# A change to a kernel

A Trainium2 kernel in raw Bass. Each change is traced through the code before it is run; then its result is given, and at the end why.

## The inputs

From the reference program:

~~~python
D_MODEL = 1024
BATCH = 1
SEQ = 512
DEPTH = 2
MIX_WIDTH = 2 * D_MODEL
HEAD_DIM = 64
BLOCK = 128
SWA_HEADS = (MIX_WIDTH // 4) // HEAD_DIM
SWA_KV_HEADS = SWA_HEADS // 4
SWA_WINDOW = 128
FOX_HEADS = (MIX_WIDTH // 4) // HEAD_DIM
SSM_HEAD_DIM = 64
SSM_HEADS = (MIX_WIDTH // 2) // SSM_HEAD_DIM
SSM_GROUPS = 2
SSM_STATE = 128
SSM_CONV = 4
SSM_CHUNK = 128
MEM_TOKENS = 256
MEM_HEADS = 4
MEM_HEAD_DIM = D_MODEL // MEM_HEADS
ROPE_THETA = 10000.0
EPS = 1e-6
NEG_INF = -1e30
SWA_W = SWA_HEADS * HEAD_DIM
SWA_KV_W = SWA_KV_HEADS * HEAD_DIM
FOX_W = FOX_HEADS * HEAD_DIM
SSM_W = SSM_HEADS * SSM_HEAD_DIM
SSM_BC_W = SSM_GROUPS * SSM_STATE
SSM_CONV_W = SSM_W + 2 * SSM_BC_W
IN_SPLITS = (SWA_W, SWA_KV_W, SWA_KV_W, SWA_W,
             FOX_W, FOX_W, FOX_W, FOX_HEADS, FOX_W,
             SSM_W, SSM_CONV_W, SSM_HEADS)
IN_W = SWA_W + 2 * SWA_KV_W + SWA_W + 4 * FOX_W + FOX_HEADS + SSM_W + SSM_CONV_W + SSM_HEADS
GRID_W = 64
CTX_LEN = 256
NA_HEADS = 6
def setup_inputs(seed=0):
    out = dict(first_inputs(seed))
    for name, value in second_inputs(seed + 1).items():
        if name != "x":
            out[name + "_2"] = value
    return out
def setup_inputs(seed=0):
    import zlib
    import numpy as np
    out = dict(_drawn_inputs(seed))
    spreads = {}
    factors = {'swa_sinks': 8.0,
     'ssm_norm_w': 2.934,
     'norm_xq_w': 8.0,
     'norm_mem_w': 8.0,
     'ctx_2': 2.879,
     'na_q_norm_2': 8.0,
     'na_k_norm_2': 8.0,
     'na_rpb_2': 6.704,
     'hg_norm_2': 2.961}
    for name, (base, spread) in spreads.items():
        noise = np.random.default_rng([zlib.crc32(name.encode()), seed]).standard_normal(out[name].shape)
        drawn = base * np.exp(spread * noise) if base else spread * noise
        out[name] = jnp.asarray(drawn.astype(out[name].dtype))
    for name, factor in factors.items():
        out[name] = (out[name] * factor).astype(out[name].dtype)
    return out
~~~

## The kernel

This version passes the check below. Parts that the changes do not touch are left out, as marked.

~~~python
import concourse.bass as bass
from concourse import mybir
from contextlib import ExitStack
import numpy as np
P = 128
D_MODEL, SEQ, DEPTH, MEM, CTX = 1024, 512, 2, 256, 256
KT = D_MODEL // P
ALL = SEQ + CTX
HD = 64
EPS = 1e-6
NEG = -1e30
GRID, NA_COLS, RPB_ROWS = 64, 16, 15
# ... lines 13 to 16 left out
C_IDENT, C_ONES, C_HEADS, C_ROT1, C_ROT2 = 0, 128, 256, 384, 512
# ... lines 18 to 24 left out
N_CONST = C_TOKEN + ALL // P
# ... lines 26 to 35 left out
def build(nc, names, out):
    f32 = mybir.dt.float32
    ALU, ACT, AX = mybir.AluOpType, mybir.ActivationFunctionType, mybir.AxisListType
    T = SEQ
    ctx = ExitStack()
    with ctx:
# ... lines 42 to 51 left out
        const = sb("const", N_CONST)
# ... lines 53 to 57 left out
        cond = sb("cond", 256)
# ... lines 59 to 67 left out
        banks = [ctx.enter_context(nc.psum_tensor(f"bank{i}", [P, 512], f32)) for i in range(6)]
# ... lines 69 to 77 left out
        def sem(name):
            return ctx.enter_context(nc.semaphore(name))
# ... lines 80 to 100 left out
        forget_in = [sem(f"forget_in{n}") for n in range(2)]
        swa_done = sem("swa_done")
        zeros_stored = sem("zeros_stored")
        rows_scaled = sem("rows_scaled")
        rows_added = sem("rows_added")
# ... lines 106 to 111 stand in the diff
        differences_ready = sem("differences_ready")
        key_exp_ready = sem("key_exp_ready")
        level_exp = sem("level_exp")
        scaled_by_pool = sem("scaled_by_pool")
        top_full = sem("top_full")
# ... lines 117 to 124 left out
        full_for_act, full_for_dve = sem("full_for_act"), sem("full_for_dve")
        freed_by_act, freed_by_dve = sem("freed_by_act"), sem("freed_by_dve")
# ... lines 127 to 132 left out
        operand_ready = sem("operand_ready")
# ... lines 134 to 136 left out
        act_input = sem("act_input")
        act_output = sem("act_output")
# ... lines 139 to 176 left out
        class Engine:
            def __init__(self, eng, step):
                self.eng, self.step, self.done, self.awaited = eng, step, {}, {}
            def nth(self, s):
                self.awaited[s.name] = self.awaited.get(s.name, 0) + 1
                return self.awaited[s.name]
# ... lines 183 to 185 left out
            def link(self, ins, s=None, wait=True):
                s = s or self.step
                self.done[s.name] = self.done.get(s.name, 0) + 1
                ins.then_inc(s, 1)
                if wait:
                    self.eng.wait_ge(s, self.done[s.name])
# ... lines 192 to 274 left out
        def _(sp):
# ... lines 276 to 278 left out
            sp.dma_start(const[:, 0:C_LEVEL], names["consts"][:, 0:C_LEVEL]).then_inc(first_consts_in, 16)
# ... lines 280 to 283 left out
            for blk, l, phase in ORDER:
# ... lines 285 to 288 left out
                for n in range(UNITS[phase]):
                    if phase == "na" and n == 6:
# ... lines 291 to 293 left out
                        sp.dma_start(work[:, RPB_AT:RPB_AT + RPB_WIDTH], names["bias"][l]).then_inc(table_in, 16)
                    if unit == RING:
                        sp.dma_start(const[:, C_LEVEL:N_CONST], names["consts"][:, C_LEVEL:N_CONST]).then_inc(rest_in, 16)
# ... lines 297 to 309 left out
            for f in range(KT):
                sp.wait_ge(result_ready, f + 1)
                sp.dma_start(out[f * P:(f + 1) * P, :], x[:, f, 0:T]).then_inc(out_done, 16)
            sp.wait_ge(out_done, 16 * KT)
        def par1(l, at, n=1, rows=slice(0, P)):
            return par[rows, l * N_PAR1 + at:l * N_PAR1 + at + n]
# ... lines 316 to 322 stand in the diff
        prev = h_sb[:, 0:3072].rearrange("p (c n) -> p c n", c=3)
        xs_dec = h_sb[:, 3072:4096].rearrange("p (r n) -> p r n", r=2)
        e_off = h_sb[:, 4096:5120].rearrange("p (r n) -> p r n", r=2)
        diff = h_sb[:, 5120:6144].rearrange("p (r n) -> p r n", r=2)
        m_dec = [prob[:, n * T:(n + 1) * T] for n in range(3)] + [levels_sb[:, 0:T]]
        c_off = [probT[:, n * T:(n + 1) * T] for n in range(3)] + [levels_sb[:, T:2 * T]]
        cbm = cpad[:, 0:1024].rearrange("p (g n) -> p g n", g=2)
        gates = flat(11264, T)
        quarter_sums = flat(12288, ALL)
        acs = flat(11776, T)
        gtmp = flat(12288, T)
        tok = small[:, 0:192]
        w_st, chunk_decay = small[:, 192:256], small[:, 256:320]
        a_neg = small[FD, 320:321]
# ... lines 337 to 346 left out
        SPANS = (slice(0, T), slice(T, ALL))
# ... lines 348 to 490 left out
        def pe_second(pe, me, claim, freed, all_read, mm, weights, project, project_tokens, quarter_squares, add_quarters, attention, unit):
            def project2(b, src, reader="act", fresh=False, parts=range(2)):
# ... lines 493 to 495 left out
                for s in parts:
# ... lines 497 to 502 left out
                    ins.then_inc(full_for_act if reader == "act" else full_for_dve, 1)
            def tokens2(b, src, grid=None):
# ... lines 505 to 507 left out
                for j in range(6):
# ... lines 509 to 514 left out
                    if j in (3, 5):
                        ins.then_inc(full_for_act, 1)
# ... lines 517 to 523 left out
            def tile_ready():
                pe.wait_ge(operand_ready, me.nth(operand_ready))
            def hgrn(l):
                hn = head_norm_at(l)
                def head_sums():
                    pe.wait_ge(squares_ready, me.nth(squares_ready))
                    for s in parts_of(l):
                        claim(6 + s, "act")
                        mm(banks[6 + s][:, 0:(T, CTX)[s]], cst(C_HEADS), hn[:, SPANS[s]], True,
                           True).then_inc(full_for_act, 1)
                def turn_keys(i):
                    pe.wait_ge(key_exp_ready, 6 * l + i + 1)
                    for s in range(2):
# ... lines 537 to 542 left out
                        ins.then_inc(full_for_act, 1)
# ... lines 544 to 576 left out
                def outputs(i, ci, made):
# ... lines 578 to 599 left out
                    if d == 1 and ci == N_CH - 1:
                        ins.then_inc(full_for_act, 1)
# ... lines 602 to 636 left out
            def out2(l, head_sums):
# ... lines 638 to 650 left out
                pe.wait_ge(operand_ready, me.nth(operand_ready))
# ... lines 652 to 664 left out
            def experts(both):
                n_tok = 6 if both else 4
                w = weights()
                for s in range(1 + both):
# ... lines 669 to 675 left out
                    ins.then_inc(full_for_act, 1)
                parts_read = freed["act"]
                def turn_tokens(groups):
                    for n in groups:
# ... lines 680 to 684 left out
                        ins.then_inc(full_for_act, 1)
# ... lines 686 to 692 left out
                pe.wait_ge(operand_ready, me.nth(operand_ready))
# ... lines 694 to 701 left out
                pe.wait_ge(operand_ready, me.nth(operand_ready))
# ... lines 703 to 709 left out
                def slot_tokens():
                    pe.wait_ge(one_hot_ready, me.nth(one_hot_ready))
# ... lines 712 to 718 left out
                def turn_rows():
                    at["rows"] = at.get("rows", 0) + 1
                    for n in range(2 * (2 + both)):
# ... lines 722 to 728 left out
                        ins.then_inc(full_for_act, 1)
                    return freed["act"]
                def transpose_one_hots(q):
                    for n in [*(n for n, _ in spread_of(both, q)), *[2] * both]:
# ... lines 733 to 736 left out
                        ins.then_inc(full_for_act, 1)
# ... lines 738 to 747 left out
                def expert_pass(what, operand, rounds, reader, between=None):
                    base = first_bank[what]
                    groups = slot_groups(both)
                    for r in range(rounds):
                        w = []
                        for g, (bank, wide, members) in enumerate(groups):
# ... lines 754 to 766 left out
                            if r == rounds - 1:
                                ins.then_inc(full_for_act if reader == "act" else full_for_dve, 1)
# ... lines 769 to 781 left out
                def transpose_hidden():
                    for n, (m, _, _) in enumerate(slot_groups(both)):
                        pe.wait_ge(operand_ready, me.nth(operand_ready))
# ... lines 785 to 788 left out
                        ins.then_inc(full_for_act, 1)
# ... lines 790 to 845 left out
            def second_layer(l):
                norms()
                def head_sum(n):
                    pe.wait_ge(squares_ready, me.nth(squares_ready))
                    for s in head_parts(l, n):
                        claim(4 + s, "act")
                        mm(banks[4 + s][:, 0:(T, CTX)[s]], cst(C_HEADS), head_sq[n][:, SPANS[s]], True,
                           True).then_inc(full_for_act, 1)
                def rotation(n):
                    pe.wait_ge(head_ready, me.nth(head_ready))
# ... lines 856 to 886 left out
                pe.wait_ge(operand_ready, me.nth(operand_ready))
# ... lines 888 to 901 left out
        def act_second(act, me, A, bank_full, evacuate, squares, quarters, deviations, logs, attention):
            def await_input():
                act.wait_ge(act_input, me.nth(act_input))
            def norms(l, shift, both=True, fresh=True):
# ... lines 906 to 917 left out
                for s in range(1 + both):
                    for k in range(KT):
# ... lines 920 to 924 left out
                        else:
                            me.link(A(o, o, ACT.Identity, bias=modc(l, shift, k, s)), operand_ready, wait=False)
# ... lines 927 to 934 left out
            def gate_logs(d):
# ... lines 936 to 944 left out
                me.link(A(e, e, ACT.Ln, bias=1.0), act_output, wait=False)
            def gate_keys(d):
                for n in range(3):
# ... lines 948 to 951 left out
                    me.link(A(e, e, ACT.Ln, bias=1.0), act_output, wait=False)
            def difference(i):
                if i == 0:
                    await_input()
                else:
                    act.wait_ge(differences_ready, me.nth(differences_ready))
            def key_exponentials(i):
# ... lines 959 to 961 left out
                for c in range(N_CH):
                    cs = slice(c * P, (c + 1) * P)
                    me.link(A(k_exp[:, cs], keys_log[:, cs], ACT.Exp, bias=ends[:, c:c + 1], scale=-1.0),
                            key_exp_ready if c == N_CH - 1 else None, wait=False)
            def key_tile(l, i):
                p, d = PASSES[i]
                w = slice(0, width(l))
                me.link(A(key_tiles[i % 2][:, w], hg_z[:, 3 * d + p, w], ACT.Exp), wait=False)
# ... lines 970 to 980 left out
            def hgrn(l):
                w, hn = slice(0, width(l)), head_norm_at(l)
                def pair_out():
                    bank_full()
                    for s in parts_of(l):
                        me.link(A(acc_o[:, SPANS[s]], banks[4 + s][:, 0:(T, CTX)[s]], ACT.Copy), freed_by_act,
                                wait=s == parts_of(l)[-1])
                    me.link(A(hn[:, w], acc_o[:, w], ACT.Square), squares_ready, wait=False)
# ... lines 989 to 998 left out
                def top_out(i, ci):
# ... lines 1000 to 1005 left out
                    for n, (_, m, early, late) in enumerate(blocks):
                        rows, cols = slice(early, early + m), slice(late, late + m)
# ... lines 1008 to 1035 left out
            def experts(both):
# ... lines 1037 to 1077 left out
                def down_out(q, half):
                    cols = slice(half * 512, half * 512 + 512)
# ... lines 1080 to 1097 left out
            def second_layer(l):
                logs()
                norms(l, 0, True, l == 0)
                def head_deviations(n):
                    w = slice(0, width(l) if n < 3 else ALL)
                    for s in head_parts(l, n):
                        bank_full()
                        me.link(A(head_sq[n][:, SPANS[s]], banks[4 + s][:, 0:(T, CTX)[s]], ACT.Ln, scale=1.0 / HD,
                                  bias=EPS), freed_by_act, wait=SPANS[s].stop == w.stop)
                    me.link(A(head_sq[n][:, w], head_sq[n][:, w], ACT.Exp, scale=-0.5), root_ready, wait=False)
                for n in range(9):
# ... lines 1109 to 1119 left out
                    if n < 4:
                        for k in (2 * n, 2 * n + 1):
                            me.link(A(by_rows(h_columns[:, k, :]), by_column(h[:, k, 0:T]), ACT.Copy),
                                    operand_ready if k == KT - 1 else None, wait=False)
# ... lines 1124 to 1156 left out
        def dve_second(dve, me, V, bank_full, await_, norm, attention):
            at = {}
            def modulated(which, both=True):
                for s in range(1 + both):
                    await_(root_ready)
                    for k in range(KT):
                        c = (which * KT + k) * 2 + s
                        me.link(V.scalar_tensor_tensor(out=h[:, k, SPANS[s]], in0=x[:, k, SPANS[s]],
                                                       scalar=mod_a[:, c:c + 1], in1=rstd[:, SPANS[s]], op0=ALU.mult,
                                                       op1=ALU.mult), act_input, wait=k == KT - 1)
# ... lines 1167 to 1176 left out
            def conv(l):
                z, at = conv_in, (1, T + 3)
                me.link(V.memset(z, 0.0))
                for n in range(6):
                    for s in parts_of(l):
                        bank = banks[7][:, 0:(T, CTX)[s]]
                        zz = z[:, at[s]:at[s] + (T, CTX)[s]]
                        await_(conv_full)
# ... lines 1185 to 1200 left out
            def head_norms(l):
                def head_norm(n):
                    await_(root_ready)
# ... lines 1204 to 1231 left out
            def gates(l):
# ... lines 1233 to 1237 left out
                await_(act_output)
# ... lines 1239 to 1246 left out
                for d in range(2):
                    if d:
                        await_(act_output)
# ... lines 1250 to 1254 left out
                    me.link(V.tensor_tensor(z, b[:, :, :], z, ALU.subtract), wait=False)
                    for n in range(3):
                        me.link(V.tensor_scalar(hg_tmp[(3 * d + n) % 4], b[:, n, :], lb[:, 3 * d + n:3 * d + n + 1], None,
                                                ALU.subtract), act_input, wait=False)
                    for n in range(3):
                        t = b[:, n, :]
                        await_(act_output)
# ... lines 1262 to 1270 left out
            def hgrn(l):
# ... lines 1272 to 1274 left out
                def level(i, n):
                    await_(act_output)
                    me.link(late_queries(V, l, i, n), scaled_ready if n == 6 else None, wait=False)
                def queries(i):
                    await_(act_output)
                    v = q_exp(l, i)[:, w]
                    me.link(V.tensor_tensor(v, v, hg_q[:, PASSES[i][0], w], ALU.mult), wait=False)
                def normed(p):
                    await_(root_ready)
# ... lines 1284 to 1288 left out
                for n in range(7):
                    me.link(level_difference(V, l, 0, n), act_input, wait=False)
# ... lines 1291 to 1293 left out
                for i, (p, d) in enumerate(PASSES):
                    if i < 2:
                        await_(sums_zeroed)
# ... lines 1297 to 1332 left out
            def choose(both):
# ... lines 1334 to 1341 left out
                await_(act_output)
# ... lines 1343 to 1382 left out
            def experts(l, both):
# ... lines 1384 to 1387 left out
                await_(one_hot_read)
# ... lines 1389 to 1399 left out
                for q in range(N_QUADS):
# ... lines 1401 to 1404 left out
                    for m, _, _ in slot_groups(both):
                        await_(act_output)
# ... lines 1407 to 1413 left out
                    if q + 1 < N_QUADS:
                        await_(one_hot_read)
# ... lines 1416 to 1454 left out
        def _(pool):
# ... lines 1456 to 1462 left out
            pool.wait_ge(zeros_stored, 16 * CHUNKS)
# ... lines 1464 to 1527 left out
        def _(pe):
# ... lines 1529 to 1533 left out
            full_sem = {"act": full_for_act, "dve": full_for_dve}
# ... lines 1535 to 1545 left out
            def mm(o, a, b, first, last):
                return nc.tensor.matmul(o, a, b, start=first, stop=last, skip_group_check=True)
            def weights(kt=KT):
                n = unit[0]
                unit[0] += 1
                slot, use, _ = places[n]
                pe.wait_ge(w_loaded[slot], 16 * use)
                return room(slot).rearrange("p (k n) -> p k n", k=kt)
            def project(b, rhs, n, reader="act", some=(0,), pieces=1, freer=None, fresh=False):
                if 0 in some:
                    claim(b, freer or reader)
                for piece in some:
                    w = weights()
                    for k in range(KT):
                        if fresh:
                            pe.wait_ge(operand_ready, me.nth(operand_ready))
# ... lines 1562 to 1576 left out
            def quarter_squares(b, tile, n):
                claim(b, "act")
                for k in range(KT):
                    if k % 2 == 0:
                        pe.wait_ge(squares_ready, me.nth(squares_ready))
                    at = slice(32 * (k % 4), 32 * (k % 4) + 32)
                    ins = mm(banks[b][at, 0:n], cst(C_ONES, 32), tile(k), k < 4, k >= 4)
                ins.then_inc(full_for_act, 1)
            def add_quarters(b, n, at=0):
                pe.wait_ge(quarters_ready, me.nth(quarters_ready))
                claim(b, None)
                mm(banks[b][:, 0:n], cst(C_ONES), quarter_sums[:, at:at + n], True, True).then_inc(full_for_act, 1)
            def in_pieces(n_units, per, rhs, lhs=None, token_major=()):
                for n in range(n_units):
# ... lines 1591 to 1593 left out
                    for piece in range(per):
# ... lines 1595 to 1606 left out
                        if piece == per - 1:
                            ins.then_inc(full_for_act, 1)
                            claim(b, "act")
                        yield
            def attention(units, scores_in, turned, beside=None, out_banks=(6, 7)):
# ... lines 1612 to 1614 left out
                for i in range(len(us) + 2):
# ... lines 1616 to 1632 left out
                    if 1 <= i <= len(us):
                        u = us[i - 1]
                        nb = u["nk"] // P
                        for c in range(0, 2 * nb, 4):
# ... lines 1637 to 1640 left out
                            for j in range(m):
                                s, kb = (c + j) // nb, (c + j) % nb
                                if kb == 0:
                                    pe.wait_ge(prob_ready, me.nth(prob_ready))
                                ins = nc.tensor.transpose(banks[b][:, j * P:(j + 1) * P],
                                                          scores_in(i - 1, s)[:, kb * P:(kb + 1) * P], ident)
                            ins.then_inc(full_for_act, 1)
# ... lines 1648 to 1671 left out
            def first_layer(l):
# ... lines 1673 to 1689 left out
                pe.wait_ge(operand_ready, me.nth(operand_ready))
                attention(swa_units(l), scores_in, turned, in_pieces(17, 2, hk, htok, range(9, 13)))
                all_read("act")
                pe.wait_ge(operand_ready, me.nth(operand_ready))
# ... lines 1694 to 1698 left out
                for c in range(CHUNKS):
                    cs = slice(c * P, (c + 1) * P)
# ... lines 1701 to 1705 left out
                pe.wait_ge(operand_ready, me.nth(operand_ready))
                for c in range(CHUNKS):
                    for g in range(2):
                        b = (2 * c + g) % 4
                        claim(b, "dve")
                        for j in range(4):
                            ins = nc.tensor.transpose(banks[b][:, j * P:(j + 1) * P],
                                                      xbc[:, 4 * g + j, c * P:(c + 1) * P], ident)
                        ins.then_inc(full_for_dve, 1)
                for g in range(2):
                    claim(g, "act")
                    for c in range(CHUNKS):
                        ins = nc.tensor.transpose(banks[g][:, c * P:(c + 1) * P],
                                                  xbc[:, 8 + g, c * P:(c + 1) * P], ident)
                    ins.then_inc(full_for_act, 1)
                for g in range(2):
                    b = (0, 3)[g]
                    claim(b, "dve")
                    for c in range(CHUNKS):
                        cs = slice(c * P, (c + 1) * P)
                        ins = mm(banks[b][:, cs], xbc[:, 8 + g, cs], xbc[:, 10 + g, cs], True, True)
                    ins.then_inc(full_for_dve, 1)
                all_read("act")
                for c in range(CHUNKS - 1):
                    for g in range(2):
                        pe.wait_ge(operand_ready, me.nth(operand_ready))
                        claim(1 + g, "dve")
                        mm(banks[1 + g][:, :], b_tok[:, g * CHUNKS + c, :], xs_dec[:, (2 * c + g) % 2, :],
                           True, True).then_inc(full_for_dve, 1)
# ... lines 1735 to 1756 stand in the diff
                def add_mod_rows(q):
                    for _ in range(4):
                        pe.wait_ge(mod_rows_ready, me.nth(mod_rows_ready))
                    for j in range(4):
# ... lines 1761 to 1776 stand in the diff
                        for earlier in range(1 + (c > 0)):
                            for hh in (2 * t, 2 * t + 1):
                                rows = slice(hh % 2 * 64, hh % 2 * 64 + 64)
                                cs, hs = slice(c * P, (c + 1) * P), slice(hh * 64, hh * 64 + 64)
                                if earlier:
                                    ins = mm(banks[b][rows, cs], prev[:, c - 1, hs], c_off[hh % 4][:, cs], False, True)
                                else:
                                    ins = mm(banks[b][rows, cs], xs_tok[:, c, hs], m_dec[hh % 4][:, cs], True, c == 0)
# ... lines 1785 to 1794 left out
                pe.wait_ge(mod_rows_ready, me.nth(mod_rows_ready))
# ... lines 1796 to 1817 left out
                pe.wait_ge(operand_ready, me.nth(operand_ready))
# ... lines 1819 to 1825 left out
        def _(act):
            me = Engine(act, act_step)
            A = nc.scalar.activation
            def bank_full():
                act.wait_ge(full_for_act, me.nth(full_for_act))
# ... lines 1831 to 1835 left out
            def squares(dst, src, n=KT, fresh=False, loading=False):
                for k in range(0, n, 2):
                    if loading:
                        act.wait_ge(x_in[k // 2], 16)
                    if fresh:
                        act.wait_ge(act_input, me.nth(act_input))
# ... lines 1842 to 1846 left out
            def deviations(b, o, copies):
                bank_full()
                me.link(A(o, banks[b][:, 0:o.shape[-1]], ACT.Ln, scale=1.0 / (D_MODEL * copies), bias=EPS))
                me.link(A(o, o, ACT.Exp, scale=-0.5), root_ready, wait=False)
            def attention(units, scores_in, turned, project_out=None, n_beside=0, per=1):
                us = list(units)
                turn = 0
                for i in range(len(us) + 1):
                    if i < len(us):
                        u = us[i]
                        for s, sub in enumerate(u["subs"]):
                            act.wait_ge(max_ready, me.nth(max_ready))
# ... lines 1859 to 1877 left out
            def fox_inputs(l, n):
                bank = banks[2 + n % 2]
                if n == 0:
# ... lines 1881 to 1885 left out
                    me.link(A(gtmp[0:72, :], gtmp[0:72, :], ACT.Ln, bias=1.0), act_output, wait=False)
# ... lines 1887 to 1895 left out
            def first_layer(l):
# ... lines 1897 to 1913 left out
                if l == 0:
                    act.wait_ge(zeros_stored, 16 * CHUNKS)
                attention(fox_units(l), scores_in, turned,
                          lambda n: evacuate(y[:, 8 + n, :], banks[2 + n % 2][:, :], ACT.Silu), 8, 2)
                def convolved(n):
                    act.wait_ge(act_input, me.nth(act_input))
                    me.link(A(xbc[:, n, :], prob[:, n % 2 * ALL:n % 2 * ALL + T], ACT.Silu,
                              bias=par1(l, A_CONVB + n)), act_output, wait=False)
                for n in range(12):
                    bank_full()
                    if n == 0:
                        act.wait_ge(act_input, me.nth(act_input))
# ... lines 1926 to 1931 left out
                    evacuate(b_tok[:, g * 4:g * 4 + 4, :], banks[g][:, :].rearrange("p (c n) -> p c n", c=4))
                act.wait_ge(act_input, me.nth(act_input))
                me.link(A(small[:, 192:320], small[:, 192:320], ACT.Exp), act_output, wait=False)
                def mod_rows_out(t):
                    for g in mod_groups_of(t):
# ... lines 1937 to 1949 stand in the diff
                me.notify(mod_rows_ready)
                act.wait_ge(act_input, me.nth(act_input))
                logs()
                squares(h[:, :, 0:T], y[:, 8:16, :])
                quarters(6, T)
# ... lines 1955 to 1962 left out
                for n in range(8):
                    if n == 1:
                        deviations(5, rstd[:, 0:T], 32)
                    evacuate(tiles(6144, 2, D_MODEL)[:, :, n * P:(n + 1) * P],
                             banks[n % 4][:, 0:MEM].rearrange("p (j n) -> p j n", j=2))
                for n in range(8):
                    evacuate(flat(n * T, T), banks[n % 4][:, :], scale=(D_MODEL // 4) ** -0.5)
# ... lines 1970 to 1974 left out
        def _(dve):
            me = Engine(dve, dve_step)
            V = nc.vector
            def bank_full():
                dve.wait_ge(full_for_dve, me.nth(full_for_dve))
            def await_(s):
                dve.wait_ge(s, me.nth(s))
            def norm(dst, src, weight, r, ready=operand_ready):
                await_(root_ready)
                for k in range(KT):
                    me.link(V.scalar_tensor_tensor(out=dst[:, k, :], in0=src[:, k, :], scalar=weight(k),
                                                   in1=rstd[:, r], op0=ALU.mult, op1=ALU.mult),
                            ready if ready is operand_ready or k % 2 else None, wait=k == KT - 1)
            def attention(units, scores_in, between=None, beside=None, beside_at=(), out_banks=(6, 7)):
# ... lines 1989 to 1991 left out
                for i in range(len(us) + 2):
# ... lines 1993 to 1995 left out
                    if i < len(us):
# ... lines 1997 to 2026 left out
                        await_(exp_ready)
                        await_(exp_ready)
# ... lines 2029 to 2052 left out
            def first_layer(l):
# ... lines 2054 to 2068 left out
                def decays():
                    await_(act_output)
                    rows = slice(0, 8)
                    me.link(V.scalar_tensor_tensor(out=gates[rows, :], in0=gates[rows, :], scalar=0.0, in1=gtmp[rows, :],
                                                   op0=ALU.min, op1=ALU.subtract))
# ... lines 2074 to 2077 left out
                    me.link(V.scalar_tensor_tensor(out=gates[FD, :], in0=gates[FD, :], scalar=0.0, in1=gtmp[FD, :],
                                                   op0=ALU.max, op1=ALU.add))
                    me.link(V.tensor_scalar(a_neg, a_neg, -1.0, None, ALU.mult))
                    me.link(V.tensor_scalar(gtmp[FD, :], gates[FD, :], a_neg, None, ALU.mult))
                    yield
                    for n in range(CHUNKS):
                        cs = slice(n * P, (n + 1) * P)
                        me.link(V.tensor_tensor_scan(acs[FD, cs], gtmp[FD, cs], gtmp[FD, cs], 0.0, ALU.add, ALU.bypass))
# ... lines 2086 to 2091 stand in the diff
                me.notify(act_input)
                for n in range(12):
                    await_(raw_ready)
                    if n >= 2:
                        await_(act_output)
                    acc = prob[:, n % 2 * ALL:n % 2 * ALL + T]
                    at = n % 2 * (T + 4)
                    me.link(V.tensor_scalar(acc, cpad[:, at:at + T], par1(l, A_CONV + 4 * n), None, ALU.mult))
                    for j in range(1, 4):
                        me.link(V.scalar_tensor_tensor(out=acc, in0=cpad[:, at + j:at + j + T],
                                                       scalar=par1(l, A_CONV + 4 * n + j), in1=acc,
                                                       op0=ALU.mult, op1=ALU.add), wait=j < 3,
                                s=act_input if j == 3 else None)
                await_(act_output)
                await_(act_output)
                me.notify(operand_ready)
                bank_full()
                me.link(V.tensor_copy(tok, banks[4][:, 0:192]), freed_by_dve)
                me.link(V.tensor_tensor(w_st, tok[:, 128:192], tok[:, 64:128], ALU.subtract))
                me.link(V.tensor_copy(chunk_decay, tok[:, 128:192]), act_input, wait=False)
                def per_head(v, c, g):
                    s = v[:, c * 16 + g * 8:c * 16 + g * 8 + 8]
                    return s.rearrange("p (e a) -> p e a", a=1).to_broadcast([P, 8, HD])
                def by_head(v):
                    return v.rearrange("p (e d) -> p e d", e=8)
                for c in range(CHUNKS):
                    for g in range(2):
                        bank_full()
                        me.link(V.tensor_tensor(by_head(xs_tok[:, c, g * T:(g + 1) * T]), by_head(banks[(2 * c + g) % 4][:, :]),
                                                per_head(tok, c, g), ALU.mult), freed_by_dve, wait=False)
                lower = cst(C_LOWER).rearrange("p (a n) -> p a n", a=1).to_broadcast([P, 4, P])
                for g in range(2):
                    bank_full()
                    me.link(V.tensor_tensor(cbm[:, g, :].rearrange("p (c n) -> p c n", c=4),
                                            banks[(0, 3)[g]][:, :].rearrange("p (c n) -> p c n", c=4), lower,
# ... lines 2127 to 2132 stand in the diff
                                            per_head(w_st, c, g), ALU.mult), operand_ready, wait=False)
                decayed(0)
                decayed(1)
                for n in range(6):
                    c, g = n // 2, n % 2
                    bank_full()
# ... lines 2139 to 2143 left out
                                                per_head(chunk_decay, c, g), ALU.mult))
                        me.link(V.tensor_tensor(s, s, banks[1 + g][:, :], ALU.add), freed_by_dve)
                    if n + 2 < 6:
                        decayed(n + 2)
                def pair_out(t):
                    bank_full()
# ... lines 2150 to 2168 stand in the diff
                norm(y[:, 8:16, :], y[:, 8:16, :], lambda k: par1(l, A_SSM + k), slice(0, T))
                bank_full()
                by_unit = banks[4][:, :].rearrange("p (n j r) -> p j n r", n=4, j=4)
                for q in range(3):
                    me.link(V.tensor_tensor(modv[l][:, 32 * q:32 * q + 32].rearrange("p (j n s) -> p j n s", j=4, n=4),
                                            by_unit[:, :, :, 2 * q:2 * q + 2],
                                            par2(l, B_MOD + 16 * q, 16).rearrange("p (j n s) -> p j n s", j=4, n=4).to_broadcast(
                                                [P, 4, 4, 2]), ALU.add), freed_by_dve if q == 2 else None)
                def added(n):
                    bank_full()
                    me.link(V.tensor_tensor(x[:, n, 0:T], x[:, n, 0:T], banks[n % 4][:, :], ALU.add), freed_by_dve)
                    if n % 2:
                        me.notify(act_input)
# ... lines 2182 to 2189 left out
                me.notify(operand_ready)
# ... lines 2191 to 2199 left out
            dve_second(dve, me, V, bank_full, await_, norm, attention)
        stack.close()
def constants():
# ... lines 2203 to 2208 left out
    half = HD // 2
# ... lines 2210 to 2244 left out
def second_tables():
    f = np.float32
    half, quarter = HD // 2, HD // 4
# ... lines 2248 to 2259 left out
def parameters(a):
    out = np.zeros((P, DEPTH * (N_PAR1 + N_PAR2)), np.float32)
    for l in range(DEPTH):
# ... lines 2263 to 2267 left out
        p[:, A_CONV:A_CONV + 48] = a["conv_w"][l].reshape(4, 12, P).transpose(2, 1, 0).reshape(P, 48)
# ... lines 2269 to 2281 left out
        p[:, B_QN] = np.tile(a["na_q_norm_2"][l], 2)
        p[:, B_KN] = np.tile(a["na_k_norm_2"][l], 2)
        p[:, B_HGN] = np.tile(a["hg_norm_2"][l], 2)
        p[:, B_LB:B_LB + 12] = a["hg_lb_logits_2"].reshape(12, P).T
        p[:, B_CONV:B_CONV + 6] = a["conv_w_2"][l].reshape(3, 2, P).transpose(2, 1, 0).reshape(P, 6)
# ... lines 2287 to 2292 stand in the diff
def first_stream(a, l):
    w = a["w_in"][l]
    at = np.cumsum([0, 512, 128, 128, 512, 512, 512, 512, 8, 512, 1024, 1536, 16])
    q_a, k_a, v_a, g_a, q_b, k_b, v_b, f_b, g_b, z, xbc, dt = (w[:, at[i]:at[i + 1]] for i in range(12))
    def paired(m):
        return m.reshape(-1, 2, 4, HD).transpose(0, 2, 1, 3).reshape(-1, 512)
    narrow = np.zeros((D_MODEL, P), w.dtype)
    narrow[:, 0:8] = f_b
    narrow[:, 32:48] = dt
    narrow[:, 64:72] = f_b
    wo = a["w_out"][l].copy()
# ... lines 2304 to 2310 stand in the diff
    q, k, v, hq, hf, hb, hi, hgate, b, c, u = (w[:, at[i]:at[i + 1]] for i in range(11))
    out = [units_of(np.concatenate([q, k, v, *(m[:, t * P:(t + 1) * P] for t in range(2) for m in (c, u, b)), hf, hb, hq, hi, hgate], axis=1)),
           units_of(a["w_out_2"][l])]
# ... lines 2314 to 2321 stand in the diff
        of = [shape(a[name][l, 4 * q + e]) for e in range(4)]
        return [of[e][r:r + 1] for r in range(4) for e in range(4)]
    n_quads = N_EXPERTS // 4
    out += quad("w_exp_gate_2", 0, in_rows)
    for q in range(n_quads):
        out += quad("w_exp_up_2", q, in_rows)
        if q + 1 < n_quads:
            out += quad("w_exp_gate_2", q + 1, in_rows)
        out += quad("w_exp_down_2", q, in_columns)
    return out
def bias_windows(rpb):
    rows = np.arange(SEQ // GRID)
    heads = []
    for hh in range(NA_HEADS):
# ... lines 2336 to 2346 left out
    return np.concatenate(heads, axis=1).astype(np.float32)
# ... lines 2348 to 2375 left out
~~~

## The check

Each version is built for the chip and then run in the instruction-level simulator with its race detector on. The run must end, and the outputs must be finite and agree with the reference within bounds. A version can fail by a data race, a semaphore race, a deadlock, NaN or inf, wrong values, a read of memory that it has not written, or a refusal by the build. The simulator fills memory that was never written with NaN and refuses most reads of bytes that still belong to an earlier tile. The race detector takes semaphore waits and drains, with what follows from them, as order. Queue order serves between TensorE's matmuls and transposes, except in the row-tile case below; on another engine it does not order a compute instruction's write after an earlier compute instruction's read, whatever the distance. It also counts as data races, when nothing orders them, two engines on one PSUM bank and 32-partition quadrant, reads included; two matmuls from different row tiles of one tiling mode into one bank and quadrant; and two Pool instructions in which different Q7 cores both read or both write the same 16 partitions, the cores being counted from each operand's start partition. A wait on an engine's compute instruction covers its earlier compute instructions. Most reads of SBUF or PSUM bytes last written under another tensor's name are refused, padding included.

## Change 1, to the kernel above

~~~diff
--- before.py
+++ after.py
@@ -106,6 +106,7 @@
         sums_in = sem("sums_in")
         quarters_ready = sem("quarters_ready")
         one_hot_read = sem("one_hot_read")
+        spread_read = sem("spread_read")
         scaled_ready = sem("scaled_ready")
         gates_ready = sem("gates_ready")
         inputs_read = sem("inputs_read")
@@ -316,7 +317,7 @@
         def par2(l, at, n=1, rows=slice(0, P)):
             base = DEPTH * N_PAR1 + l * N_PAR2
             return par[rows, base + at:base + at + n]
-        FD, CHUNKS, HEADS = slice(32, 48), SEQ // P, 16
+        FD, FD2, CHUNKS, HEADS = slice(32, 48), slice(96, 112), SEQ // P, 16
         SUM_BANKS = (0, 1, 6)
         xbc = tiles(0, 12, T)
         xs_tok, b_tok = tiles(6144, CHUNKS, D_MODEL), tiles(10240, 8, P)
@@ -1735,22 +1736,22 @@
                 def broadcast_sums(hh):
                     if hh >= HEADS:
                         return
-                    b = SUM_BANKS[hh % 3]
+                    b, rows = SUM_BANKS[hh % 3], (FD, FD2)[hh % 2]
                     claim(b, None)
-                    one = const[FD, C_IDENT + 32 + hh:C_IDENT + 33 + hh]
-                    mm(banks[b][:, :], one.to_broadcast([16, P]), acs[FD, :], True, True).then_inc(full_for_act, 1)
+                    one = const[rows, C_IDENT + rows.start + hh:C_IDENT + rows.start + hh + 1]
+                    mm(banks[b][:, :], one.to_broadcast([16, P]), acs[rows, :], True, True).then_inc(full_for_act, 1)
                 def mod_unit(n):
                     if n % 16 == 3 and n > 16:
                         add_mod_rows(n // 16 - 1)
                     b = 2 + n // 4 % 2
                     if n % 4 == 0:
                         claim(b, "act")
-                    w = weights()
-                    for k in range(KT):
+                    w = weights(2)
+                    for j in range(2):
+                        k = n % 4 * 2 + j
                         g = slice(32 * (k % 4), 32 * (k % 4) + 32)
-                        ins = mm(banks[b][g, n % 4 * P:(n % 4 + 1) * P], cond[:, 32 * k:32 * k + 32], w[:, k, :],
-                                 k < 4, k >= 4)
-                        if k == 0:
+                        ins = mm(banks[b][g, :], cond[:, 32 * k:32 * k + 32], w[:, j, :], k < 4, k >= 4)
+                        if j == 0:
                             ins.then_inc(w_turn, 1)
                     if n % 4 == 3:
                         ins.then_inc(full_for_act, 1)
@@ -1761,16 +1762,18 @@
                         ins = mm(banks[7][32 * j:32 * j + 32, :], cst(C_PICK + 4 - 2 * q, 32), mod_rows[j], q == 0, q == 2)
                     if q == 2:
                         ins.then_inc(full_for_act, 1)
-                for hh in range(3):
+                for hh in range(2):
                     broadcast_sums(hh)
                 pe.wait_ge(cond_ready, me.nth(cond_ready))
                 claim(7, "act")
                 for t in range(HEADS // 2):
                     for n in range(PER_PAIR):
                         mod_unit(PER_PAIR * t + n)
+                    pe.wait_ge(spread_read, HEADS * l + 2 * t + 1)
+                    for half in range(2):
+                        broadcast_sums(2 * t + 2 + half)
                     for half in range(2):
                         pe.wait_ge(operand_ready, me.nth(operand_ready))
-                        broadcast_sums(2 * t + half + 3)
                     b = 4 + t % 2
                     claim(b, "dve")
                     for c in range(CHUNKS):
@@ -1937,13 +1940,21 @@
                         bank_full()
                         me.link(A(mod_rows[g % 4], banks[2 + g % 2][:, :], ACT.Copy), freed_by_act)
                         me.notify(mod_rows_ready)
-                for hh in range(HEADS):
-                    bank_full()
-                    me.link(A(e_off[:, hh % 2, :], banks[SUM_BANKS[hh % 3]][:, :], ACT.Exp), act_output, wait=False)
+                def spread_exponential(hh):
+                    if hh >= HEADS:
+                        return
                     if hh >= 2 and hh % 2 == 0:
                         mod_rows_out(hh // 2 - 1)
-                    act.wait_ge(act_input, me.nth(act_input))
-                    me.link(A(diff[:, hh % 2, :], diff[:, hh % 2, :], ACT.Exp), act_output, wait=False)
+                    bank_full()
+                    me.link(A(e_off[:, hh % 2, P:T], banks[SUM_BANKS[hh % 3]][:, P:T], ACT.Exp), act_output, wait=False)
+                spread_exponential(0)
+                for hh in range(HEADS):
+                    spread_exponential(hh + 1)
+                    act.wait_ge(spread_read, HEADS * l + hh + 1)
+                    for c in range(CHUNKS):
+                        v = diff[:, hh % 2, c * P:(c + 1) * P]
+                        me.link(A(v, v, ACT.Exp, bias=tok[:, c * 16 + hh:c * 16 + hh + 1]),
+                                act_output if c == CHUNKS - 1 else None, wait=False)
                 mod_rows_out(HEADS // 2 - 1)
                 bank_full()
                 me.link(A(mod_sums, banks[7][:, :], ACT.Copy), freed_by_act)
@@ -2086,6 +2097,7 @@
                 attention(swa_units(l), scores_in, decays())
                 me.notify(operand_ready)
                 me.notify(swa_done)
+                me.link(V.tensor_copy(acs[FD2, :], acs[FD, :]), wait=False)
                 attention(fox_units(l), scores_in)
                 for r in range(2):
                     me.link(V.memset(cpad[:, r * (T + 4):r * (T + 4) + 3], 0.0))
@@ -2127,6 +2139,7 @@
                                             ALU.mult), freed_by_dve)
                 await_(act_output)
                 dve.wait_ge(freed_by_dve, me.done["freed_by_dve"])
+                me.link(V.tensor_scalar(tok[:, 0:64], tok[:, 64:128], -1.0, None, ALU.mult), wait=False)
                 def decayed(n):
                     c, g = n // 2, n % 2
                     me.link(V.tensor_tensor(by_head(xs_dec[:, n % 2, :]), by_head(xs_tok[:, c, g * T:(g + 1) * T]),
@@ -2150,19 +2163,23 @@
                     me.link(V.scalar_tensor_tensor(out=gtmp, in0=xbc[:, t, :], scalar=par1(l, A_SKIP + t),
                                                    in1=banks[4 + t % 2][:, :], op0=ALU.mult, op1=ALU.add), freed_by_dve)
                     me.link(V.tensor_tensor(y[:, 8 + t, :], y[:, 8 + t, :], gtmp, ALU.mult))
-                for hh in range(HEADS):
-                    r, g = hh % 2, hh // 8
+                chunked = lambda v: v.rearrange("p (c n) -> p c n", c=CHUNKS)
+                acs_tok = lambda hh: tok[:, 64:128].rearrange("p (c e) -> p c e", c=CHUNKS)[:, :, hh:hh + 1].to_broadcast(
+                    [P, CHUNKS, P])
+                def decay_keyed(hh):
                     await_(act_output)
-                    for c in range(CHUNKS):
-                        cs = slice(c * P, (c + 1) * P)
-                        me.link(V.tensor_scalar(diff[:, r, cs], banks[SUM_BANKS[hh % 3]][:, cs],
-                                                tok[:, 64 + c * 16 + hh:65 + c * 16 + hh],
-                                                0.0, ALU.subtract, ALU.min), act_input if c == 3 else None, wait=False)
-                    await_(act_output)
-                    me.link(V.tensor_tensor(m_dec[hh % 4], diff[:, r, :], cbm[:, g, :], ALU.mult), wait=False)
-                    me.link(V.tensor_tensor(c_off[hh % 4], xbc[:, 10 + g, :], e_off[:, r, :], ALU.mult),
-                            operand_ready)
-                    if hh >= 3 and r:
+                    me.link(V.tensor_tensor(m_dec[hh % 4], diff[:, hh % 2, :], cbm[:, hh // 8, :], ALU.mult), operand_ready)
+                for hh in range(HEADS + 1):
+                    if hh < HEADS:
+                        r, g = hh % 2, hh // 8
+                        await_(act_output)
+                        me.link(V.tensor_tensor(c_off[hh % 4][:, P:T], xbc[:, 10 + g, P:T], e_off[:, r, P:T], ALU.mult),
+                                wait=False)
+                        me.link(V.tensor_tensor(chunked(diff[:, r, :]), chunked(banks[SUM_BANKS[hh % 3]][:, :]), acs_tok(hh),
+                                                ALU.min), spread_read, wait=False)
+                    if hh:
+                        decay_keyed(hh - 1)
+                    if hh >= 3 and hh % 2:
                         pair_out((hh - 3) // 2)
                 pair_out(7)
                 me.notify(act_input)
@@ -2287,6 +2304,8 @@
         p[:, B_COND:B_COND + 16:2] = columns(a["c_2"][0])
         p[:, B_COND + 1:B_COND + 16:2] = columns(a["c_ctx_2"])
     return out
+def in_rows(w):
+    return w.reshape(4, 2, P, 512).transpose(0, 2, 1, 3).reshape(4, P, 1024)
 def units_of(w):
     k, n = w.shape[0] // (KT * P), w.shape[1] // P
     return w.reshape(k, KT, P, n, P).transpose(3, 0, 2, 1, 4).reshape(n * k, P, KT * P)
@@ -2304,7 +2323,7 @@
     wo[0:512] = a["w_out"][l][0:512].reshape(2, 4, HD, -1).transpose(1, 0, 2, 3).reshape(512, -1)
     cols = np.concatenate([paired(q_a), k_a, v_a, paired(g_a), narrow, q_b, k_b, v_b, g_b, z, xbc], axis=1)
     out1 = units_of(wo)[[0, 2, 4, 6, 1, 3, 5, 7, 8, 9, 10, 11, 12, 13, 14, 15]]
-    return [units_of(cols), units_of(a["w_mod_2"][l]), out1] + [units_of(a[n][l]) for n in ("w_mk", "w_mv", "w_mq", "w_mo")]
+    return [units_of(cols), np.concatenate([in_rows(a["w_mod_2"][l][:, g:g + 512]) for g in range(0, 6 * D_MODEL, 512)]), out1] + [units_of(a[n][l]) for n in ("w_mk", "w_mv", "w_mq", "w_mo")]
 def second_stream(a, l):
     w = a["w_in_2"][l]
     at = np.cumsum([0] + [384] * 8 + [256] * 3)
@@ -2314,8 +2333,6 @@
     router = np.zeros((D_MODEL, P), w.dtype)
     router[:, 0:N_EXPERTS] = a["w_router_2"][l]
     out.append(units_of(router))
-    def in_rows(w):
-        return w.reshape(4, 2, P, 512).transpose(0, 2, 1, 3).reshape(4, P, 1024)
     def in_columns(w):
         return w.reshape(2, 2, P, 2, 512).transpose(3, 0, 2, 1, 4).reshape(4, P, 1024)
     def quad(name, q, shape):
~~~

### Trace

1. The hunks in order.
 - A new semaphore `spread_read`.
 - A new row slice `FD2` = 96..111.
 - `broadcast_sums` alternates rows FD/FD2 over banks 0, 1, 6. `mod_unit` takes a two-row-block weight slot and writes 512 columns per matmul in banks 2/3.
 - The PE loop starts with two broadcasts, then waits on `spread_read` and issues two more per pair.
 - ACT gets `spread_exponential`, and `diff` gets Exp with a bias from `tok`.
 - DVE copies `acs` to FD2 and writes `tok[:, 0:64]`. Its head loop is skewed by one, with `operand_ready` on `m_dec`.
 - On the host, `in_rows` moves to module level and `w_mod_2` is repacked.

2. Host layout. `in_rows` reshapes a (1024, 512) slice to (4, 2, 128, 512), then to (4, 128, 1024), so unit u holds k=2u and 2u+1. Twelve slices give 48 units of 1024 columns, the old count and width. `weights(2)` views a slot as [128, 2, 512], and `k = n % 4 * 2 + j` gives 0,1 | 2,3 | 4,5 | 6,7. The function is still found by `quad("w_exp_gate_2", 0, in_rows)` as a global. The weights match.

3. Does accumulation survive? k=0..3 start quadrants 0..3 over the whole 512 columns, and k=4..7 add to the same quadrants with start false. The Trainium skill's page on PSUM says a first matmul clears the bank's bits over the quadrants written. Each start precedes its only addend, and no other group is open there. The bank ends as four partial rows per 512 columns, the old layout. `w_turn` still rises once per unit, at j == 0.

4. New operand rows. `one` is column C_IDENT+96+hh over rows 96..111, whose single one is at row 96+hh; `acs[FD2]` row hh is a copy of FD row hh. The TensorE page of the Trainium skill allows start partitions 0/32/64/96, and lhsT and rhs both start at 96. The copy follows a linked scan in `decays()`, and the later waited memset of `cpad` covers it before the DVE notifies that PE needs. All 16 rows are written, so no NaN enters. Other users of rows 96..111 of those columns are not printed; the FD rows of the same columns must survive the same span.

5. Different row tiles into one bank? Heads hh and hh+3 share a bank and have opposite parity: B0 (rows 32) and B3 (rows 96) in bank 0. B3 is issued after `pe.wait_ge(spread_read, HEADS*l + 2*t + 1)` with t=0, value 1. That increment is on head 0's `diff` read, which followed E0, which followed B0's `full_for_act`. B2 goes to bank 6, claimed. At t=1, B4 reuses bank 1 (head 1) and B5 bank 6 (head 2); value 3 means heads 0..2 were read. At t=6, value 13: B14 follows head 11 and B15 head 12. At t=7 heads 16, 17 return. ACT's bank read precedes DVE's through `act_output`, so no two engines overlap on a bank.

6. Does the `full_for_act` order match? With 48 units over 8 pairs, six per pair, PE emits B0, B1, group 0 (n=3), B2, B3, groups 1, 2 (n=7, 11), B4, B5, group 3, and so on. ACT consumes B0, then B1, then `mod_rows_out(0)` before B2, then B3, `mod_rows_out(1)` before B4. The move of `mod_rows_out` ahead of `bank_full` follows the move of the broadcasts behind the units. The body of `mod_groups_of` is left out and unchanged.

7. `act_output` order. ACT gives E0, E1, D0, E2, D1, ..., E15, D14, D15. DVE awaits E0 at hh=0; E1 then D0 at hh=1; E2, D1 at hh=2; only D15 at hh=16. They agree. The 16 `act_input` signals and 16 waits vanish together; the notify after `pair_out(7)` still meets ACT's wait.

8. Can it lock? PE at t=0 waits for spread_read 1, needing only E0. It then issues B2, B3 and waits for two `operand_ready`, the second from `decay_keyed(1)` at hh=2, which first needs E2; B2 is already issued. `pair_out(0)` at hh=3 needs E3 and D2: B3 is out, and D2 needs head 2 read. Unit 19 (t=3) waits for groups 0..3; group 3 is copied before E6, at ACT trip 5, after D4, which needs only B4 and earlier. Unit 35 (t=5) needs group 7, ended by unit 31 in the same pair. ACT reaches `mod_rows_out(5)` at trip 11 after D10, which needs head 10 and B10, issued at t=4. Group 7 comes before group 8, so unit 35 proceeds. `pair_out` runs at hh=3,5,...,15 for 0..6, then 7: eight. No cycle.

9. Overwrites. E(hh+1) overwrites head hh-1's `e_off` after ACT's wait for spread_read hh; `c_off(hh-1)` precedes that increment on DVE, so it is covered. `diff(hh)` overwrites slot hh-2 after `decay_keyed(hh-2)`, linked with a wait. `c_off[4]` at hh=4 replaces slot 0 after `pair_out(0)` at hh=3 showed that PE had read it; `m_dec(4)` comes later still. `c_off` is written without a wait, but `operand_ready` on a later DVE instruction covers it. For c=0 PE takes no `c_off`, so the unwritten P columns are never read.

10. `tok[:, 0:64]`. Its old contents scaled `xs_tok`; the `dve.wait_ge(freed_by_dve, ...)` just above the new write closes those reads. ACT reads it only after spread_read, on a later DVE instruction. Value: min(acs_l, acs_s) - acs_s equals min(acs_l - acs_s, 0), what the removed subtract/min gave. The index c*16+hh matches in both halves.

11. Legality. The new `tensor_tensor` has one PSUM input and one SBUF broadcast view [128, 4, 128], one PSUM tensor as allowed. The bias is a [128, 1] column, as ACTIVATE takes. The `spread_read` totals are 16 per layer, and the thresholds use HEADS*l, without clears.

12. Weighing: the riskiest access is B(hh+3) from the other row tile into the bank of head hh, closed by the `spread_read` wait before the two broadcasts. The residual doubt lies in unprinted users of `acs` rows 96..111 and in `claim`. The forecast is a pass.

Verdict before the run: it passes the check (chance of passing: 84 in 100).

### Result

The version passed the check. It also gave the right result on a Trainium2 chip.

## Why change 1 passed

A near version failed with a data race:

~~~text
PsumBankConflict: PSUM bank conflict (core 0): PE WRITE(bank5) and the earlier DVE READ(bank5) both use PSUM bank 5, partitions 0-31, and nothing orders them: the earlier instruction is DVE instruction #461 and engine PE is only synchronized with DVE instructions through #460.
[cut]
~~~

From that version to this one:

~~~diff
--- before.py
+++ after.py
@@ -2180,6 +2180,6 @@
                     if hh:
                         decay_keyed(hh - 1)
-                    if hh >= 4 and r == 0:
-                        pair_out(hh // 2 - 2)
+                    if hh >= 3 and hh % 2:
+                        pair_out((hh - 3) // 2)
                 pair_out(7)
                 me.notify(act_input)
~~~

The kernel could most easily have broken in the skewed loop `for hh in range(HEADS + 1)`. Its extra trip, hh = 16, skips `if hh < HEADS:`, so `r` keeps its value 1 from hh = 15.

This version tests `if hh >= 3 and hh % 2:` and calls `pair_out((hh - 3) // 2)`. It runs at hh = 3, 5, ..., 15 for pairs 0 to 6; the closing `pair_out(7)` makes eight, one for each of PE's eight pairs.

The near version tested `hh >= 4 and r == 0`. That holds at hh = 4, 6, ..., 14, pairs 0 to 5. At hh = 16 the stale `r` is 1, so pair 6 is skipped and only seven calls run.

`pair_out(7)` then likely takes pair 6's signal through `bank_full()` and reads `banks[4 + t % 2]`, bank 5, before PE's pair 7 is finished there. The message fits: PE WRITE and an earlier DVE READ of bank 5, with PE ordered only through DVE #460 and the read being #461. It names the bank but not the source lines.

The rule, from the check and the Trainium skill's page on PSUM, is that two engines on one bank and quadrant must be ordered.

The trace in hindsight. Step 8 decided it: "pair_out runs at hh=3,5,...,15 for 0..6, then 7: eight." That count is exactly what the near version misses by one, though the step did not remark that `r` is stale on trip 16.

One clause of step 8 is too narrow. It says D4 needs only B4 and earlier, but ACT's trip 4 runs `spread_exponential(5)` before D4, so D4 also waits for B5. PE issues B5 together with B4 at t = 1, so the step's conclusion stands. 

Step 6's six units a pair comes from 48 units over 8 pairs, since `PER_PAIR` is not printed; the body of `mod_groups_of` is left out too, and step 8's unit numbers rest on both. Step 5 leans partly on the unprinted `claim`. The pass settles, for this run, the doubts in step 12 about other users of `acs` rows 96..111 and about `claim`; the chip run separately gave the right result.

To carry over. When a loop is skewed by one and gains a trip, count the consumer's calls against the producer's signals, and check on the extra trip every variable set only inside the guarded part.
